# A change to a kernel

A Trainium2 kernel in Tile for eight cores. Each change is traced through the code before it is run; then its result is given, and at the end why.

## The inputs

From the reference program:

~~~python
D_MODEL = 1024
BATCH = 1
SEQ = 1024
DEPTH = 1
MIX_WIDTH = D_MODEL
GLA_WIDTH = MIX_WIDTH // 2
CONV_WIDTH = MIX_WIDTH - GLA_WIDTH
GLA_HEADS = 4
GLA_DV = GLA_WIDTH // GLA_HEADS
GLA_DK = GLA_DV // 2
GLA_KEY_WIDTH = GLA_HEADS * GLA_DK
GATE_RANK = 16
GATE_TAU = 16.0
CHUNK = 64
CONV_GROUPS = 8
CONV_K = 3
D_FF = 2816
EPS = 1e-6
SPLIT_SIZES = (GLA_KEY_WIDTH,
               GLA_KEY_WIDTH,
               GLA_WIDTH,
               GLA_WIDTH,
               GATE_RANK,
               CONV_WIDTH,
               CONV_WIDTH,
               CONV_WIDTH)
SPLIT_POINTS = tuple(int(v) for v in np.cumsum(SPLIT_SIZES)[:-1])
PROJ_WIDTH = int(sum(SPLIT_SIZES))
kernel_name = "hymba_style_gla_shortconv_macaron"
_drawn_inputs = setup_float32
def setup_float32(seed: int = 0) -> dict:
    key = jax.random.key(0)
    ks = jax.random.split(key, 20)
    f32 = jnp.float32
    def nrm(k, shape, fan_in):
        return jax.random.normal(k, shape, f32) * (fan_in ** -0.5)
    def gain(k, shape):
        return 1.0 + 0.02 * jax.random.normal(k, shape, f32)
    return {
        "x": jax.random.normal(ks[0], (BATCH, SEQ, D_MODEL), f32),
        "ffn1_norm": gain(ks[1], (DEPTH, D_MODEL)),
        "ffn1_w_gate": nrm(ks[2], (DEPTH, D_MODEL, D_FF), D_MODEL),
        "ffn1_w_up": nrm(ks[3], (DEPTH, D_MODEL, D_FF), D_MODEL),
        "ffn1_w_down": nrm(ks[4], (DEPTH, D_FF, D_MODEL), D_FF),
        "mix_norm": gain(ks[5], (DEPTH, D_MODEL)),
        "w_in": nrm(ks[6], (DEPTH, D_MODEL, PROJ_WIDTH), D_MODEL),
        "w_a2": nrm(ks[7], (DEPTH, GATE_RANK, GLA_KEY_WIDTH), GATE_RANK),
        "b_a": 0.01 * jax.random.normal(ks[8], (DEPTH, GLA_KEY_WIDTH), f32),
        "gla_out_norm": gain(ks[9], (DEPTH, GLA_DV)),
        "conv_w": nrm(ks[10], (DEPTH, CONV_K, CONV_WIDTH), CONV_K),
        "w_out": nrm(ks[11], (DEPTH, MIX_WIDTH, D_MODEL), MIX_WIDTH),
        "ffn2_norm": gain(ks[12], (DEPTH, D_MODEL)),
        "ffn2_w_gate": nrm(ks[13], (DEPTH, D_MODEL, D_FF), D_MODEL),
        "ffn2_w_up": nrm(ks[14], (DEPTH, D_MODEL, D_FF), D_MODEL),
        "ffn2_w_down": nrm(ks[15], (DEPTH, D_FF, D_MODEL), D_FF),
        "final_norm": gain(ks[16], (D_MODEL,)),
    }
def setup_float32(seed=0):
    import zlib
    import numpy as np
    out = dict(_drawn_inputs(seed))
    spreads = {}
    factors = {'ffn1_norm': 4.558,
     'b_a': 23.446,
     'gla_out_norm': 34.388,
     'ffn2_norm': 8.0,
     'final_norm': 8.177}
    for name, (base, spread) in spreads.items():
        noise = np.random.default_rng([zlib.crc32(name.encode()), seed]).standard_normal(out[name].shape)
        drawn = base * np.exp(spread * noise) if base else spread * noise
        out[name] = __import__('jax').numpy.asarray(drawn.astype(out[name].dtype))
    for name, factor in factors.items():
        out[name] = (out[name] * factor).astype(out[name].dtype)
    return out
def setup_inputs():
    return {k: jnp.asarray(v).astype(jnp.bfloat16) for k, v in setup_float32(0).items()}
~~~

## The kernel

This version passes the check below. Parts that the changes do not touch are left out, as marked.

~~~python
import contextlib
import ml_dtypes
import numpy as np
import concourse.bass as bass
from concourse import mybir
from concourse.replica_groups import get_cc_xor_peer_info
ALL = ("core_a", "core_b", "hbm")
BF = mybir.dt.bfloat16
F32 = mybir.dt.float32
ACT = mybir.ActivationFunctionType
OP = mybir.AluOpType
AX = mybir.AxisListType
G8 = [list(range(8))]
D, S, FF = 1024, 1024, 2816
TOK = 128
EPS = 1e-6
DEPTH = 3
FW = FF // 2
NF = FW // 128
NPC = (FW + 255) // 256
NG = 6
PAYW = 128 + 2
GROUPS = (6, 4, 1)
BUFS = {"gu": 10, "wd": 3}
def input_shard_spec():
    return {
        "x": (None, ("core_a", "core_b"), None),
        "ffn1_w_gate": (None, None, ("hbm",)),
        "ffn1_w_up": (None, None, ("hbm",)),
        "ffn1_w_down": (None, ("hbm",), None),
        "ffn2_w_gate": (None, None, ("hbm",)),
        "ffn2_w_up": (None, None, ("hbm",)),
        "ffn2_w_down": (None, None, ("hbm",)),
        "final_norm": (("hbm",),),
    }
def _tables():
    c1 = np.zeros((128, 129), np.float32)
    cum = np.zeros((128, NG, 128), np.float32)
    mask = np.zeros((128, 4, 128), np.float32)
    j = np.arange(128)
    c1[:, 128] = 1.0
    for i in range(128):
        m = (i // 16) * 16 + 7
        blk = ((j > m) & (j <= i)).astype(np.float32) - ((j > i) & (j <= m)).astype(np.float32)
        c1[:, i] = j > i
        cum[:, 0, i] = -blk
        cum[:, 4, i] = blk
        cum[:, 5, i] = j <= i
        for n, s in enumerate((64, 32, 16)):
            base = (i // (2 * s)) * 2 * s
            ref = base + s - 1
            if i > ref:
                cum[:, 1 + n, i] = (j > ref) & (j <= i)
                mask[:, 1 + n, i] = (j >= base) & (j <= ref)
            else:
                cum[:, 1 + n, i] = (j > i) & (j <= ref)
        mask[:, 0, i] = (j // 16 == i // 16) & (j <= i)
    return c1 / 16.0, cum / 16.0, mask
def _rank_tables():
    t = np.zeros((8, 80), np.float32)
    for p in range(8):
        for a in range(p):
            t[p, a * 8 + a + 1 : a * 8 + p] = 1.0
            t[p, 64 + a] = 1.0
        if p:
            t[p, 72 + p - 1] = 1.0
    return t
def kernel(tc, ins, outs):
    nc = tc.nc
    out = outs[0]
    c1_np, cum_np, mask_np = _tables()
    bf = lambda a: np.ascontiguousarray(a.astype(ml_dtypes.bfloat16))
    id_d = nc.inline_tensor(bf(np.eye(128, dtype=np.float32)), name="ident_table")
    tab_d = nc.inline_tensor(
        bf(np.concatenate([cum_np.reshape(128, -1), mask_np.reshape(128, -1), c1_np], axis=1)), name="mixer_tables"
    )
    rank_d = nc.inline_tensor(_rank_tables(), name="rank_tables")
    with contextlib.ExitStack() as st:
        const = st.enter_context(tc.sbuf_pool(name="const", bufs=1))
        work = st.enter_context(tc.sbuf_pool(name="work", bufs=2))
        wring = st.enter_context(tc.sbuf_pool(name="wring", bufs=1))
        psum = st.enter_context(tc.psum_pool(name="psum", bufs=1))
        turn = [0]
        def ps(shape, name, dt=F32):
            turn[0] += 1
            tag, bufs = (("m", 3), ("m", 3), ("m", 3), ("n", 2), ("n", 2))[turn[0] % 5]
            return psum.tile(shape, dt, name=name, tag=tag, bufs=bufs)
        def psm(shape, name, dt=F32):
            return psum.tile(shape, dt, name=name, tag="m", bufs=3)
        def psx(shape, name, dt=F32):
            return psum.tile(shape, dt, name=name, tag="x", bufs=1)
        ident = const.tile([128, 128], BF, name="ident")
        tab = const.tile([128, (NG + 4) * 128 + 129], BF, name="tab")
        cum = tab[:, 0 : NG * 128]
        mask = tab[:, NG * 128 : (NG + 4) * 128].rearrange("p (a b) -> p a b", a=4)
        c1 = tab[:, (NG + 4) * 128 :]
        rt = const.tile([128, 80], F32, name="rt")
        mhalf = const.tile([128, 8], F32, name="mhalf")
        warmt = const.tile([128, 128], BF, name="warmt")
        xx = work.tile([128, 2 * D], BF, name="xx", bufs=1)
        xs = [xx[:, i * D : i * D + D] for i in range(2)]
        core = {}
        res = const.tile([128, D], F32, name="res")
        vrow = const.tile([36, 128], BF, name="vrow")
        vcol = const.tile([128, 36], F32, name="vcol")
        wa = const.tile([128, 8, 16], BF, name="wa")
        wa2 = const.tile([16, 256], BF, name="wa2")
        ba = const.tile([128, 256], BF, name="ba")
        go = const.tile([128, 128], BF, name="go")
        gf = const.tile([128, 512], BF, name="gf")
        hM = [const.tile([128, 2, m, 128], BF, name=f"hM{i}") for i, m in enumerate(GROUPS)]
        dg = const.tile([128, 12, 128], BF, name="dg")
        big = const.tile([128, 8 * D], BF, name="big")
        yg = big[:].rearrange("p (s r d) -> p s r d", s=2, r=8)
        tiles = {}
        hR = []
        queue = []
        free = dict(BUFS, hold=0)
        def want(key, tag, emit):
            queue.append((key, tag, emit))
        def pump():
            while queue and (queue[0][1] is None or free[queue[0][1]] > 0):
                key, tag, emit = queue.pop(0)
                if tag is None:
                    emit(None)
                    continue
                free[tag] -= 1
                if tag == "hold":
                    emit(None)
                    continue
                t = wring.tile([128, 4096], BF, name=f"w_{tag}", tag=tag, bufs=BUFS[tag])
                emit(t)
                tiles[key] = t
        def done(*keys):
            for k in keys:
                tiles.pop(k)
                free["wd" if k[0] == "wd" else "gu"] += 1
            pump()
        flight = []
        holds = []
        scr = const.tile([1, 2], BF, name="scr")
        def wait_for(later_, earlier):
            tc.add_manual_dep(
                later_.ins,
                earlier.ins.name,
                mybir.DependencyInfo(mybir.DependencyClass.Sync, mybir.DependencyReason.DATA),
                reason="order of the DMAs",
            )
        def wdma(dst, src):
            ins_ = nc.sync.dma_start(out=dst, in_=src)
            on = [flight[-DEPTH]] if len(flight) >= 7 else []
            for i in on + holds:
                wait_for(ins_, i)
            holds.clear()
            flight.append(ins_)
        def release(*instructions):
            holds.extend(instructions)
            free["hold"] += 1
            pump()
        def gu_view(n, p, t):
            w = min(256, FW - p * 256)
            return t[:, 0 : 16 * w].rearrange("p (w k c) -> p w k c", w=2, k=8)
        def load_gu(n, p, parts=1):
            def emit(t):
                v = gu_view(n, p, t)
                w = v.shape[-1]
                for i, nm in enumerate(("gate", "up")):
                    src = ins[f"ffn{n}_w_{nm}"][0].rearrange("(k p) f -> p k f", p=128)
                    cuts = (0, 2, 4, 8) if parts == 2 and i == 0 else range(0, 9, 8 // parts)
                    for k, e in zip(cuts, cuts[1:]):
                        wdma(v[:, i, k:e, :], src[:, k:e, p * 256 : p * 256 + w])
            want(("gu", n, p), "gu", emit)
        def load_wd(n, q):
            def emit(t):
                v = t[:].rearrange("p (k d) -> p k d", k=4)
                f1 = min(q * 4 + 4, FW // 128)
                src = ins[f"ffn{n}_w_down"][0].rearrange("(k p) d -> p k d", p=128)
                for f in range(q * 4, f1, 2):
                    e = min(f + 2, f1)
                    rest.append(lambda f=f, e=e: wdma(v[:, f - q * 4 : e - q * 4, :], src[:, f:e, :]))
                rest.pop(0)()
            rest = []
            want(("wd", n, q), "wd", emit)
            return lambda: want(None, None, lambda _: rest.pop(0)())
        def load_wd2(q):
            def emit(t):
                v = t[:].rearrange("p (k d) -> p k d", k=8)
                for a, b in (((0, 4), (4, 8)), ((8, NF), (NF, 16)), ((16, 19), (19, 22)))[q]:
                    row = core["own"] * FW if a < NF else core["own"] * -FW + FW
                    row = row + (a % NF) * 128
                    src = ins["ffn2_w_down"][0, bass.ds(row, (b - a) * 128), :]
                    wdma(v[:, a - 8 * q : b - 8 * q, :], src.rearrange("(k p) d -> p k d", p=128))
            want(("wd", 2, q), "wd", emit)
        w_in = ins["w_in"][0].rearrange("(k p) c -> p k c", p=128)
        def load_in(key, c0):
            def emit(t):
                v = t[:].rearrange("p (k c) -> p k c", k=8)
                split = key in ("v", "b")
                cuts = (0, 2, 4, 8) if split else (0, 4, 8)
                parts = [lambda k=k, e=e: wdma(v[:, k:e, :], w_in[:, k:e, c0 : c0 + 512]) for k, e in zip(cuts, cuts[1:])]
                if split:
                    parts.pop(0)()
                    rest.extend(parts)
                else:
                    for part in parts:
                        part()
            rest = []
            want((key,), "gu", emit)
            if key in ("v", "b"):
                want(None, "hold", lambda _: [part() for part in rest])
        def load_out(q):
            def emit(t):
                src = ins["w_out"][0].rearrange("(k p) d -> p k d", p=128)
                v = t[:].rearrange("p (k d) -> p k d", k=4)
                for k in (0, 2):
                    wdma(v[:, k : k + 2, :], src[:, q * 4 + k : q * 4 + k + 2, :])
            want(("wo", q), "gu", emit)
        def small_loads(_):
            nc.sync.dma_start(out=tab[:], in_=tab_d[:])
            nc.sync.dma_start(out=wa[:], in_=w_in[:, :, 1536:1552])
            nc.sync.dma_start(out=wa2[:], in_=ins["w_a2"][0])
            nc.sync.dma_start(out=ba[:], in_=ins["b_a"][0:1, :].to_broadcast([128, 256]))
            nc.sync.dma_start(out=go[:], in_=ins["gla_out_norm"][0:1, :].to_broadcast([128, 128]))
            nc.sync.dma_start(out=rt[:], in_=rank_d[bass.ds(core["pid"], 1), :].to_broadcast([128, 80]))
        def read_core(_):
            core["pid"] = nc.partition_id()
            core["own"] = core["pid"] % 2
        def late_loads(_):
            nc.sync.dma_start(
                out=gf[:], in_=ins["final_norm"].rearrange("(o d) -> o d", o=1).to_broadcast([128, 512])
            )
        def ffn_loads(n):
            for p in range(NPC):
                load_gu(n, p, 2 if n == 1 and p == 0 else 1)
                if n == 1 and p == 0:
                    want(None, None, read_core)
                if n == 1 and p in (3, 4):
                    more()
                if n == 1 and p in (2, 3, 5):
                    more = load_wd(n, (p - 1) // 2)
            if n == 1:
                more()
            else:
                for q in range(3):
                    load_wd2(q)
        ffn_loads(1)
        want(None, None, small_loads)
        for key, c0 in (("qk", 0), ("v", 512), ("u", 1552), ("c", 2576), ("g", 1024), ("b", 2064)):
            load_in(key, c0)
        load_out(1)
        load_out(0)
        def rsqrt_mean(dst, src, n):
            w = dst.shape[-1]
            m = work.tile([128, w], F32, name="rs_m")
            mv = m[:] if len(src.shape) == 2 else m[:].rearrange("p (a b) -> p a b", a=src.shape[1])
            nc.vector.tensor_scalar(mv, src, 1.0 / n, EPS, OP.mult, OP.add)
            nc.gpsimd.tensor_tensor(dst, m[:], mhalf[:, 0:w], OP.pow)
        def bc(rb, n):
            return rb[:].rearrange("p (o t) -> p o t", o=1).to_broadcast([128, n, 128])
        def hi_lo(r, w):
            hi = work.tile([128, w], BF, name="r_hi")
            lo = work.tile([128, w], BF, name="r_lo")
            nc.vector.tensor_copy(hi[:], r)
            nc.vector.tensor_tensor(lo[:], r, hi[:], OP.subtract)
            return hi, lo
        def spread(hl, name):
            w = hl[0].shape[-1]
            pb = psx([128, w * 128], "pb")
            for i in range(w):
                for j, h in enumerate(hl):
# ... lines 271 to 277 left out
            rb = const.tile([128, w * 128], F32, name=f"rb_{name}")
            nc.scalar.copy(rb[:], pb[:])
            return rb
        opened = []
        def exchange(outs_, sems, stream):
            close()
            cm = tc.collective(replica_groups=G8, shared_outs=outs_, sems=sems, stream=stream)
            cc = cm.__enter__()
            opened.append([cm, cc, 0])
        def close():
            while opened:
                opened.pop()[0].__exit__(None, None, None)
        def next_sem():
            o = opened[-1]
            o[2] += 1
            return o[1], o[1].sems[o[2] - 1]
        def swap(dst, src):
            cc, sem = next_sem()
            for arm in tc.SwitchCoreId([mybir.EngineType.Pool]):
                peer = get_cc_xor_peer_info(arm.logical, 1, node_id_4=arm.node_id_4)
                cc.remote_dma(
                    dst,
                    src(arm.logical % 2) if callable(src) else src,
                    remote_sem=sem,
                    pid=peer.peer_pid,
                    routing_id=peer.peer_routing_id,
                    dma_engine_mask=peer.peer_dma_mask,
                )
                cc.wait_inc(sem, bin(peer.peer_dma_mask).count("1"), acquire=[dst])
        def gather(dst, src):
            cc, sem = next_sem()
            inc = cc.remote_dma_broadcast_einops(dst, src, remote_sem=sem, repeat="R p f -> S p R f")
            cc.wait_inc(sem, inc, acquire=[dst])
        def glu(pg, rb, dst, shape):
            gu = work.tile([128, 2, *shape], F32, name="gu", bufs=3)
            nc.vector.tensor_tensor(gu[:], pg, rb, OP.mult)
            sl = work.tile([128, *shape], F32, name="sl")
            nc.scalar.activation(sl[:], gu[:, 0], ACT.Silu)
            return lambda: nc.vector.tensor_tensor(dst, sl[:], gu[:, 1], OP.mult)
        def conv_diag(n):
            nc.gpsimd.tensor_scalar(dg[:, n, :], ident[:], vcol[:, 24 + n : 25 + n], 0.0, OP.mult, OP.add)
        def ffn_pair(xT, rb_of):
            n, nf = 1, NF
            def hP(f):
                g = 0 if f < 6 else 1 if f < 10 else 2
                return hM[g][:, :, f - (0, 6, 10)[g], :]
            acc = []
            oth = [psum.tile([128, 512], F32, name=f"oth{h}", tag="n", bufs=2) for h in range(2)]
            def down(dst, ft, side, h):
                w = tiles["wd", n, ft // 4][:].rearrange("p (k d) -> p k d", k=4)
                nc.tensor.matmul(
                    dst[h][:],
                    lhsT=hP(ft)[:, side, :],
                    rhs=w[:, ft % 4, h * 512 : (h + 1) * 512],
                    start=ft == 0,
                    stop=ft == nf - 1,
                )
            def gu_pair(pg, w, c, i, ks):
                for k in ks:
                    nc.tensor.matmul(
                        pg[:, i, :],
                        lhsT=w[:, i, k, c : c + 128],
                        rhs=xT[k // 2][:, k % 2, :],
                        start=k == 0,
                        stop=k == 7,
                    )
            snd = work.tile([128, D], BF, name="snd", tag="xbn", bufs=2)
            rcv = work.tile([128, D], BF, name="rcv", bufs=1)
            exchange([rcv[:]], 1, "pp")
            late = []
            last = []
            for f in range(nf):
                w = gu_view(n, f // 2, tiles["gu", n, f // 2])
                c = (f % 2) * 128
                if f == 0:
                    pgs = [
                        psum.tile([128, 2, 256], F32, name="pg", tag=f"acc{ff}", bufs=1) for ff in range(2)
# ... lines 355 to 366 left out
                for ff in {5: (0,), 6: (1,), 7: (2, 3), 8: (4, 5), 9: (6,), 10: (7,)}.get(f, ()):
                    for h in range(2):
                        down(oth, ff, 1, h)
                late.append((f, pg))
                if f >= 1:
                    rb = rb_of()
                    last += [
                        glu(
                            pp[:].rearrange("p i (s t) -> p i s t", s=2),
                            rb[:].rearrange("p (o s t) -> p o s t", o=1, s=2).to_broadcast([128, 2, 2, 128]),
                            hP(ff),
                            [2, 128],
                        )
                        for ff, pp in late
                    ]
                    while len(last) > (f < nf - 1):
                        last.pop(0)()
                    late = []
                if f == 3:
                    pvc = psx([128, 36], "pvc", BF)
                    nc.tensor.transpose(pvc[:], vrow[:], ident[0:36, 0:36])
                    nc.vector.tensor_copy(vcol[:, 8:36], pvc[:, 8:36])
                elif 4 <= f < 10:
                    conv_diag(2 * f - 8)
                    conv_diag(2 * f - 7)
                    if f == 6:
                        nc.gpsimd.tensor_copy(res[:], xx[:, bass.ds(core["own"] * D, D)])
                if f % 2 == 1 or f == nf - 1:
                    done(("gu", n, f // 2))
            for h in range(2):
                acc.append(psum.tile([128, 512], F32, name=f"acc{h}", tag=f"acc{h}", bufs=1))
                down(oth, nf - 3, 1, h)
            for f in range(3):
                down(acc, f, 0, 0)
            for f in (nf - 2, nf - 1):
                for h in range(2):
                    down(oth, f, 1, h)
            nc.scalar.preload_act_table_set("natural_log_exp_and_others")
            sent = [
                nc.scalar.copy(snd[:, 0:512], oth[0][:]),
                nc.vector.tensor_copy(snd[:, 512:1024], oth[1][:]),
            ]
            swap(rcv[:], snd[:])
            release(*sent)
            for f in range(3, nf):
                down(acc, f, 0, 0)
            for h in range(2):
                sl = slice(h * 512, h * 512 + 512)
                later.append(
                    lambda sl=sl: nc.vector.scalar_tensor_tensor(res[:, sl], rcv[:, sl], 0.5, res[:, sl], OP.mult, OP.add)
                )
            later.pop(0)()
            hooks = yield acc[0]
            for f in range(nf):
                down(acc, f, 0, 1)
                if f == 2:
                    later.pop(0)()
                if f in (4, 7):
                    hooks.pop(0)()
            for q in range(3):
                done(("wd", n, q))
            yield acc[1]
        def ffn2(xT, xTo, hooks, rs, rs_o, ys):
            n = 2
            def down(acc, kt, slot, c0, c):
                w = tiles["wd", n, kt // 8][:].rearrange("p (k d) -> p k d", k=8)
                i = kt % NF
                g = 0 if i < 6 else 1 if i < 10 else 2
                nc.tensor.matmul(
                    acc[:, 0:c],
                    lhsT=(hM if kt < NF else hR)[g][:, slot, i - (0, 6, 10)[g], :],
                    rhs=w[:, kt % 8, c0 : c0 + c],
                    start=kt == 0,
                    stop=kt == 21,
                )
            def regions(p):
                return [(i, f) for i in range(2) for f in range(min(2, NF - 2 * p))]
            def gu_mm(pg, p, src, ks, first, last, which=(0, 1)):
                w = gu_view(n, p, tiles["gu", n, p])
                rg = [a for a in regions(p) if a[0] in which]
                for i, f in rg:
                    for k in ks:
                        nc.tensor.matmul(
                            pg[:, i, f, :],
                            lhsT=w[:, i, k, f * 128 : (f + 1) * 128],
                            rhs=src[:, k, :],
                            start=first(i, f, k),
                            stop=last(i, f, k),
                        )
            def act(p, pg, rb, side):
                m = min(2, NF - 2 * p)
                g = 0 if p < 3 else 1 if p < 5 else 2
                o = 2 * p - (0, 6, 10)[g]
                own = core["own"]
                slot = own if side == 0 else own * -1 + 1
                dst = hM[g][:, bass.ds(slot, 1), o : o + m, :].rearrange("p s m t -> p (s m) t")
                r = rb[:].rearrange("p (a b t) -> p a b t", a=1, b=1).to_broadcast([128, 2, m, 128])
                return glu(pg[:, :, 0:m, :], r, dst, [m, 128])
            pgs = [ps([128, 2, 2, 128], "pg") for _ in range(2)]
            for p, i, h in ((0, 0, 0), (0, 1, 0), (1, 0, 0), (0, 0, 1), (0, 1, 1), (1, 0, 1), (1, 1, 0), (1, 1, 1)):
                gu_mm(
# ... lines 468 to 480 left out
            def drain(n):
                while len(steps) > n:
                    steps.pop(0)()
            rb = rs()
            for pp, g in late:
                steps.append(act(pp, g, rb, 0))
            pg = ps([128, 2, 2, 128], "pg")
            gu_mm(pg, 2, xT, *whole)
            steps.append(act(2, pg, rb, 0))
            drain(2)
            rbo = None
            for p in range(NPC):
                if p < 2:
                    pg = psum.tile([128, 2, 2, 128], F32, name="pg", tag=f"acc{p}", bufs=1)
                else:
                    pg = ps([128, 2, 2, 128], "pg")
                gu_mm(pg, p, xTo, *whole)
                if p == 0:
# ... lines 499 to 519 left out
            acc = [psum.tile([128, 512], F32, name=f"accE{q}", tag=f"acc{q}", bufs=1) for q in range(2)]
            for kt in order[:12]:
                for q in range(2):
                    down(acc[q], kt, 0, 256 * q, 256)
            for q in range(2):
                for kt in order[12:]:
                    down(acc[q], kt, 0, 256 * q, 256)
                yield 0, acc[q][:, 0:256], 256 * q
            for c0, c in ((0, 256), (256, 128), (384, 128)):
                t = psm([128, 512], "accO")
                for kt in order:
                    down(t, kt, 1, c0, c)
                yield 1, t[:, 0:c], c0
            done(*[("gu", n, p) for p in range(NPC)])
            done(*[("wd", n, q) for q in range(3)])
        def finish(acc, h, scale, xbn, xT, gcol, name, other):
            hooks = []
            for qt in range(2):
                c0 = h * 512 + qt * 256
                nc.vector.scalar_tensor_tensor(
                    xbn[:, c0 : c0 + 256],
                    acc[:, qt * 256 : qt * 256 + 256],
                    scale,
                    res[:, c0 : c0 + 256],
# ... lines 544 to 546 left out
                def hook(qt=qt, c0=c0):
                    pt = ps([128, 2, 128], "pt", BF)
                    k0 = c0 // 128
                    for k in range(2):
# ... lines 551 to 561 left out
                    if qt == 1:
                        def update():
                            sl = slice(h * 512, h * 512 + 512)
                            nc.vector.scalar_tensor_tensor(res[:, sl], acc[:], scale, res[:, sl], OP.mult, OP.add)
                        later.append(update)
                        if other is not None:
                            swap(other[:, 4 * h : 4 * h + 4, :], xT[:, 4 * h : 4 * h + 4, :])
                hooks.append(hook)
            sq = work.tile([128, 512], BF, name="sq")
            nc.scalar.activation(
                sq[:], xbn[:, h * 512 : h * 512 + 512], ACT.Square, accum_out=ssn[name][:, h : h + 1]
            )
            return hooks
        later = []
        ssn = {k: const.tile([128, 4], F32, name=f"ssn_{k}") for k in "abc"}
        def row_r(name, n=2):
            ss = work.tile([128, 1], F32, name="ss2")
            nc.vector.reduce_sum(ss[:], ssn[name][:, 0:n], axis=AX.X)
            r = const.tile([128, 1], F32, name=f"r_{name}")
            rsqrt_mean(r[:], ss[:], D)
            return r
        def win(key):
            return tiles[(key,)][:].rearrange("p (k c) -> p k c", k=8)
        def proj4(xT, key, rng=range(4), pt=None):
            w = win(key)
            if pt is None:
                pt = ps([128, 4, 128], f"p_{key}")
            for t in rng:
                for k in range(8):
                    nc.tensor.matmul(
                        pt[:, t, :], lhsT=w[:, k, t * 128 : (t + 1) * 128], rhs=xT[:, k, :], start=k == 0, stop=k == 7
                    )
            return pt
        def proj_tok(xT, key):
            w = win(key)
            pt = ps([128, 512], f"p_{key}")
            for k in range(8):
                nc.tensor.matmul(pt[:], lhsT=xT[:, k, :], rhs=w[:, k, :], start=k == 0, stop=k == 7)
            return pt
        def mixer(xT, hooks, xTo, ro2):
            gat = work.tile([128, 8, PAYW], F32, name="gat", bufs=1)
            gat2 = work.tile([128, 8, 4], F32, name="gat2", bufs=1)
            exchange([gat[:], gat2[:]], 2, "mix")
            pa = psx([16, 128], "pa")
            wq = win("qk")
            pqk = ps([128, 4, 128], "p_qk")
            for h in range(2):
                ks = range(4 * h, 4 * h + 4)
                for k in ks:
                    nc.tensor.matmul(pa[:], lhsT=wa[:, k, :], rhs=xT[:, k, :], start=k == 0, stop=k == 7)
                for t in range(4):
# ... lines 613 to 622 left out
                    if h == 1 and t == 0:
                        asb = work.tile([16, 128], BF, name="asb", bufs=1)
                        nc.scalar.copy(asb[:], pa[:])
                        r = row_r("a")
                    if h == 1 and t == 1:
                        hl = hi_lo(r[:], 1)
                        pz = ps([128, 256], "pz")
                        nc.tensor.matmul(pz[:], lhsT=asb[:], rhs=wa2[:], start=True, stop=True)
            z = work.tile([128, 256], F32, name="z", bufs=1)
            nc.vector.scalar_tensor_tensor(z[:], pz[:], r[:], ba[:], OP.mult, OP.add)
            az = work.tile([128, 256], F32, name="az", bufs=1)
            nc.vector.scalar_tensor_tensor(az[:], z[:], -1.0, z[:], OP.mult, OP.min)
            rb = spread(hl, "mix")
            m = work.tile([128, 256], F32, name="m", bufs=1)
# ... lines 637 to 641 left out
            rsq = const.tile([128, 128], F32, name="rsq")
            nc.gpsimd.tensor_tensor(rsq[:], rb[:], rb[:], OP.mult)
            lg = work.tile([128, 256], BF, name="lg", bufs=1)
            nc.vector.tensor_tensor(lg[:], m[:], az[:], OP.subtract)
            kk = work.tile([128, 2, 128], BF, name="kk", bufs=1)
            q = work.tile([128, 2, 128], BF, name="q", bufs=1)
# ... lines 648 to 650 left out
            pay = work.tile([128, PAYW], F32, name="pay", bufs=1)
            pe1 = ps([128, 2, 129], "pe1")
            for hp in range(2):
                nc.tensor.matmul(
                    pe1[:, hp, :], lhsT=lg[:, hp * 128 : (hp + 1) * 128], rhs=c1, start=True, stop=True
                )
            E1 = work.tile([128, 2, 128], BF, name="E1", bufs=1)
            nc.scalar.activation(E1[:], pe1[:, :, 0:128], ACT.Exp)
            nc.scalar.copy(pay[:, 128:130], pe1[:, :, 128])
            v = work.tile([128, 512], BF, name="v", bufs=1)
            nc.scalar.activation(v[:], pv[:], ACT.Copy, scale=r[:])
            done(("v",))
            ke1 = work.tile([128, 2, 128], BF, name="ke1", bufs=1)
            nc.vector.tensor_tensor(ke1[:], E1[:], kk[:], OP.mult)
            pu = proj4(xT, "u", range(2), psum.tile([128, 4, 128], F32, name="pu", tag="acc0", bufs=1))
            pkt = ps([128, 2, 128], "pkt", BF)
            for hp in range(2):
                nc.tensor.transpose(pkt[:, hp, :], ke1[:, hp, :], ident[:])
            kt = work.tile([128, 2, 128], BF, name="kt", bufs=1)
            nc.vector.tensor_copy(kt[:], pkt[:])
            later.pop(0)()
            proj4(xT, "u", range(2, 3), pu)
            pst = [ps([128, 256], f"pst{hp}") for hp in range(2)]
            for hp in range(2):
                nc.tensor.matmul(
# ... lines 676 to 686 left out
            t1 = work.tile([128, 4, 128], F32, name="t1", bufs=1)
# ... lines 688 to 691 left out
            W = work.tile([128, 2, 8], BF, name="W", bufs=1)
            def rank_weights():
                lw = work.tile([128, 2, 8, 8], F32, name="lw", bufs=1)
                for hp in range(2):
                    nc.gpsimd.tensor_tensor(
                        lw[:, hp, :, :],
                        rt[:, 0:64].rearrange("p (a b) -> p a b", a=8),
# ... lines 699 to 701 left out
                for n in (4, 2, 1):
                    nc.gpsimd.tensor_tensor(
                        lw[:, :, :, 0:n], lw[:, :, :, 0:n], lw[:, :, :, n : 2 * n], OP.add
                    )
                ls = work.tile([128, 2, 8], F32, name="ls", bufs=1)
                nc.scalar.activation(ls[:], lw[:, :, :, 0], ACT.Exp)
                nc.gpsimd.tensor_tensor(
                    W[:],
                    ls[:],
# ... lines 711 to 713 left out
            def weigh(hp, eng):
                eng.tensor_tensor(
                    sw[:, hp, 0:7, :],
                    gs[:, 0:7, hp, :],
                    W[:, hp, 0:7].rearrange("p (r o) -> p r o", o=1).to_broadcast([128, 7, 128]),
                    OP.mult,
                )
            E = big[:, 4096:5632].rearrange("p (h g t) -> p h g t", h=2, g=NG)
            qe = work.tile([128, 2, 5, 128], BF, name="qe", bufs=1)
            ke = work.tile([128, 2, 4, 128], BF, name="ke", bufs=1)
            def decays(hp, a):
                pe = ps([128, 3, 128], "pe")
                nc.tensor.matmul(
                    pe[:].rearrange("p a b -> p (a b)"),
                    lhsT=lg[:, hp * 128 : (hp + 1) * 128],
                    rhs=cum[:, a * 128 : (a + 3) * 128],
                    start=True,
                    stop=True,
                )
                nc.scalar.activation(E[:, hp, a : a + 3, :], pe[:], ACT.Exp)
            def mul_e(dst, src, hp, a, n):
                nc.vector.tensor_tensor(
                    dst[:, hp, :, :],
                    E[:, hp, a : a + n, :],
                    src[:, hp, :].rearrange("p (o t) -> p o t", o=1).to_broadcast([128, n, 128]),
                    OP.mult,
                )
# ... lines 741 to 743 left out
            pc = proj4(xT, "c", range(4), psum.tile([128, 4, 128], F32, name="pc", tag="acc1", bufs=1))
            rank_weights()
            weigh(1, nc.gpsimd)
            for hp in range(2):
                mul_e(ke, kk, hp, 0, 4)
                mul_e(qe, q, hp, 1, 5)
            uc = work.tile([128, 4, 130], BF, name="uc", bufs=1)
            nc.vector.tensor_tensor(uc[:, :, 2:130], t1[:], pc[:], OP.mult)
            pay2 = work.tile([128, 4], F32, name="pay2", bufs=1)
# ... lines 753 to 755 left out
            done(("c",))
            nc.sync.dma_start(out=scr[:, 0:1], in_=gat2[0:1, 0, 0:1].bitcast(BF)[:, 0:1])
            ffn_loads(2)
            want(None, None, late_loads)
            pump()
            P = big[:, 0:2048].rearrange("p (h n t) -> p h n t", h=4, n=4)
            pbf = const.tile([128, 2, 4, 128], BF, name="pbf")
            def scores(hp):
                pS = [ps([128, 4, 128], "pS") for _ in range(2)]
                for n, (ki, qi) in enumerate(((0, 3), (1, 0), (2, 1), (3, 2))):
                    for o in (0, 64):
                        nc.tensor.matmul(
                            pS[o // 64][:, n, :],
                            lhsT=ke[o : o + 64, hp, ki, :],
                            rhs=qe[o : o + 64, hp, qi, :],
                            start=True,
                            stop=True,
                        )
                return pS
            pS = scores(0)
            for i in range(2):
                nc.vector.tensor_tensor(P[:, i, :, :], pS[i][:], mask, OP.mult)
            pS = scores(1)
            for i in range(2):
# ... lines 780 to 782 left out
            for i in range(2):
                nc.vector.tensor_tensor(P[:, 2 + i, :, :], pbf[:, i], mask, OP.mult)
            weigh(0, nc.vector)
            sgl = big[:, 5632:6656].bitcast(F32)
            nc.scalar.activation(sgl, pg[:], ACT.Silu, scale=r[:])
            done(("g",))
            sgg = work.tile([128, 4, 128], F32, name="sgg", bufs=1)
            nc.gpsimd.tensor_tensor(
                sgg[:],
                sgl.rearrange("p (a b) -> p a b", a=4),
                go[:].rearrange("p (o b) -> p o b", o=1).to_broadcast([128, 4, 128]),
                OP.mult,
            )
            po = [ps([128, 2, 128], f"po{i}") for i in range(2)]
            for h in range(4):
                for n in range(4):
# ... lines 799 to 807 left out
                    for o in (0, 64):
                        nc.tensor.matmul(
                            po[o // 64][:, hp, :],
                            lhsT=qe[o : o + 64, hp, 4, :],
                            rhs=sw[o : o + 64, hp, rr, :],
                            start=False,
                            stop=rr == 6 and hp == 0,
                        )
            on = work.tile([128, 4, 128], BF, name="on", bufs=1)
            sso = work.tile([128, 4], F32, name="sso", bufs=1)
            for h in range(4):
                sq = work.tile([128, 128], BF, name="sqo")
                nc.scalar.activation(sq[:], po[h % 2][:, h // 2, :], ACT.Square, accum_out=sso[:, h : h + 1])
            hl2 = work.tile([128, 8, 8], F32, name="hl2", bufs=1)
            nc.vector.tensor_tensor(
                hl2[:],
                gat2[:].bitcast(BF),
                rt[:, 72:80].rearrange("p (r o) -> p r o", o=1).to_broadcast([128, 8, 8]),
                OP.mult,
            )
            hs = work.tile([128, 8], F32, name="hs", bufs=1)
            nc.vector.reduce_sum(hs[:], hl2[:].rearrange("p r c -> p c r"), axis=AX.X)
            nc.vector.tensor_copy(uc[:, :, 0:2], hs[:].rearrange("p (a b) -> p a b", a=4))
            for i in range(2):
                nc.vector.tensor_tensor(
                    on[:].rearrange("p (a b) c -> p b a c", b=2)[:, i],
                    po[i][:],
                    sgg[:].rearrange("p (a b) c -> p b a c", b=2)[:, i],
                    OP.mult,
                )
            pb_ = [ps([128, 4, 128], "p_b") for _ in range(2)]
            proj4(xT, "b", range(1), pb_[0])
            pcv = ps([128, 4, 128], "pcv")
            for t4 in range(4):
                for t in range(3):
                    nc.tensor.matmul(
                        pcv[:, t4, :],
                        lhsT=dg[:, t * 4 + t4, :],
                        rhs=uc[:, t4, t : t + 128],
                        start=t == 0,
                        stop=t == 2,
                    )
            proj4(xT, "b", range(1, 2), pb_[0])
            proj4(xT, "b", range(2, 4), pb_[1])
            ro = work.tile([128, 4], F32, name="ro", bufs=1)
            rsqrt_mean(ro[:], sso[:], 128)
            cv = big[:, 6656:7680].bitcast(F32).rearrange("p (a b) -> p a b", a=4)
            nc.vector.tensor_tensor(cv[:], pcv[:], bc(rb, 4), OP.mult)
            ozT = work.tile([128, 8, 128], BF, name="ozT", bufs=1)
            nc.vector.tensor_tensor(ozT[:, 4:6, :], cv[:, 0:2], pb_[0][:, 0:2], OP.mult)
            done(("b",))
            dr = work.tile([128, 4, 128], BF, name="dr", bufs=1)
            for h in range(2):
                nc.vector.tensor_scalar(dr[:, h, :], ident[:], ro[:, h : h + 1], None, OP.mult)
            nc.vector.tensor_tensor(ozT[:, 6:8, :], cv[:, 2:4], pb_[1][:, 2:4], OP.mult)
            for h in range(2, 4):
                nc.scalar.activation(dr[:, h, :], ident[:], ACT.Copy, scale=ro[:, h : h + 1])
            acc = [psum.tile([128, 512], F32, name=f"acc{h}", tag=f"acc{h}", bufs=1) for h in range(2)]
            def outp(t, h):
                w = tiles["wo", t // 4][:].rearrange("p (k d) -> p k d", k=4)
                nc.tensor.matmul(
                    acc[h][:],
                    lhsT=ozT[:, t, :],
                    rhs=w[:, t % 4, h * 512 : (h + 1) * 512],
                    start=t == 4,
                    stop=t == 3,
                )
            for t in (4, 5):
                outp(t, 0)
            for i in range(2):
                pt = ps([128, 2, 128], "pto")
                for h in range(2):
                    nc.tensor.matmul(
# ... lines 881 to 889 left out
            for t in range(4):
                outp(t, 0)
            hooks = yield acc[0]
            for t in (5, 6, 7, 0, 1, 2, 3):
                outp(t, 1)
# ... lines 895 to 897 left out
            done(("wo", 0))
            yield acc[1]
        E_ = mybir.EngineType
        with tc.manual_schedule(engines={E_.PE, E_.Activation, E_.DVE, E_.Pool, E_.SP}):
# ... lines 902 to 904 left out
            nc.scalar.dma_start(out=ident[:], in_=id_d[:])
            nc.gpsimd.dma_start(out=vrow[0:8, :], in_=ins[rows[0]][0].rearrange("(k p) -> k p", p=128))
            for i in range(2):
                nc.sync.dma_start(out=xs[i], in_=ins["x"][0, i * 128 : (i + 1) * 128, :])
            nc.scalar.preload_act_table_set("silu_and_others")
            pump()
# ... lines 911 to 914 left out
            ssx = const.tile([128, 2], F32, name="ssx")
            xTp = [const.tile([128, 2, 256], BF, name=f"xTp{j}") for j in range(4)]
            pvc = psx([128, 8], "pvc", BF)
            nc.tensor.transpose(pvc[:], vrow[0:8, :], ident[0:8, 0:8])
            nc.vector.tensor_copy(vcol[:, 0:8], pvc[:])
            pts = [[], []]
            def turn_x(i):
                for k in range(8):
                    if k == 0 or k == 4 or (i == 1 and k == 2):
                        t = psum.tile([128, 4, 128], BF, name=f"pts{i}{k}", tag="nm"[i], bufs=2 + i)
                    pts[i].append(t[:, k % (2 if i == 1 and k < 4 else 4), :])
                    nc.tensor.transpose(pts[i][k], xs[i][:, k * 128 : k * 128 + 128], ident[:])
                    if k % 2 == 1:
                        c = 2 if i == 1 and k < 4 else 4
                        pts[i][k // 2 * 2] = t[:, (k - 1) % c : (k - 1) % c + 2, :]
# ... lines 930 to 949 left out
            sqx = [work.tile([128, D], BF, name="sqx", tag="xbn", bufs=2) for _ in range(2)]
# ... lines 951 to 954 left out
            rx = work.tile([128, 4], F32, name="rx")
# ... lines 956 to 965 left out
            def rb1():
                if "f1" not in rbs:
                    rbs["f1"] = spread(hlx, "f1")
                return rbs["f1"]
            def stage(gen, scale, name, gcol, other=None):
                xbn = work.tile([128, D], BF, name="xbn", bufs=2)
                xTn = work.tile([128, 8, 128], BF, name="xT", bufs=2)
                hooks = finish(next(gen), 0, scale, xbn, xTn, gcol, name, other)
                hooks = finish(gen.send(hooks), 1, scale, xbn, xTn, gcol, name, other)
                for _ in gen:
                    pass
                return xTn, hooks
            xT1, hooks = stage(ffn_pair(xTp, rb1), 0.5, "a", 8)
            xTo = work.tile([128, 8, 128], BF, name="xTo", bufs=1)
            ro2 = const.tile([128, 1], F32, name="ro2")
            xT2, hooks = stage(mixer(xT1, hooks, xTo, ro2), 1.0, "b", 16, xTo)
            rp = work.tile([128, 2 * 512], F32, name="rp", tag="gat", bufs=1)
            hR.extend(
                work.tile([128, 2, m, 128], BF, name=f"hR{i}", tag=f"hR{i}" if i else "xx", bufs=1)
                for i, m in enumerate(GROUPS)
            )
            rr = work.tile([128, 512], F32, name="rr", tag="rcv", bufs=1)
            sg = [const.tile([128, 8, 2 + i], F32, name=f"sg{i}") for i in range(2)]
            ssy = [const.tile([128, 2 + i], F32, name=f"ssy{i}") for i in range(2)]
            eps = const.tile([128, 1], F32, name="eps")
            nc.vector.memset(eps[:], EPS)
            def rs():
                r = row_r("b")
                swap(ro2[:], r[:])
                rb = spread(hi_lo(r[:], 1), "f2")
                while later:
                    later.pop(0)()
                return rb
            def ys():
                exchange([rr[:], *[t[:] for t in hR], yg, *[t[:] for t in sg]], 11, "ys")
                swap(rr[:], lambda par: res[:, (1 - par) * 512 : (1 - par) * 512 + 512])
            def rs_o():
                return spread(hi_lo(ro2[:], 1), "f2o")
            def out_rows(slot):
                ss = work.tile([128, 4], F32, name="ssf")
                nc.vector.reduce_sum(ss[:], sg[slot][:].rearrange("p (a r) q -> p a (r q)", a=4), axis=AX.X)
                rt_ = work.tile([128, 4], F32, name="rtf")
                nc.scalar.activation(rt_[:], ss[:], ACT.Sqrt, scale=1.0 / D, bias=eps[:])
                r = work.tile([128, 4], F32, name="rf")
                nc.vector.reciprocal(r[:], rt_[:])
                for a in range(4):
                    y = yg[:, slot, 2 * a : 2 * a + 2, :].rearrange("p r d -> p (r d)")
                    nc.vector.tensor_scalar(y, y, r[:, a : a + 1], None, OP.mult)
                    row = a * 256 + slot * 128
                    yield nc.sync.dma_start(out=out[0, row : row + 128, :], in_=y)
            stores = out_rows(0)
            o = core["own"]
            for n, (slot, acc, c0) in enumerate(ffn2(xT2, xTo, hooks, rs, rs_o, ys)):
                if n == 0:
                    nc.scalar.preload_act_table_set("sqrt_and_others")
                    nc.gpsimd.tensor_copy(rp[:, bass.ds(o * 512, 512)], res[:, bass.ds(o * 512, 512)])
                    nc.gpsimd.tensor_copy(rp[:, bass.ds(o * -512 + 512, 512)], rr[:])
                c = acc.shape[-1]
                sl = slice(slot * 512 + c0, slot * 512 + c0 + c)
                yt = work.tile([128, 256], BF, name="y", bufs=4)
                y = yt[:, 0:c]
                nc.vector.scalar_tensor_tensor(rp[:, sl], acc, 0.5, rp[:, sl], OP.mult, OP.add)
                last = nc.vector.tensor_tensor(y, rp[:, sl], gf[:, c0 : c0 + c], OP.mult)
                sq = work.tile([128, 512], BF, name="sq")
# ... lines 1030 to 1042 left out
~~~

## The check

Each version is built for the chip and then run in the instruction-level simulator with its race detector on. The run must end, and the outputs must be finite and agree with the reference within bounds. A version can fail by a data race, a semaphore race, a deadlock, NaN or inf, wrong values, a read of memory that it has not written, or a refusal by the build. The simulator fills memory that was never written with NaN and refuses most reads of bytes that still belong to an earlier tile. Tile gives a tile its slot at its first write; tiles of one tag take their slots in the order in which the code first writes them, while other ready work may be reordered; a deadlock over slots is found when the kernel is built.

## Change 1, to the kernel above

~~~diff
--- before.py
+++ after.py
@@ -55,7 +55,7 @@
             else:
                 cum[:, 1 + n, i] = (j > i) & (j <= ref)
         mask[:, 0, i] = (j // 16 == i // 16) & (j <= i)
-    return c1 / 16.0, cum / 16.0, mask
+    return c1, cum, mask
 def _rank_tables():
     t = np.zeros((8, 80), np.float32)
     for p in range(8):
@@ -72,7 +72,8 @@
     bf = lambda a: np.ascontiguousarray(a.astype(ml_dtypes.bfloat16))
     id_d = nc.inline_tensor(bf(np.eye(128, dtype=np.float32)), name="ident_table")
     tab_d = nc.inline_tensor(
-        bf(np.concatenate([cum_np.reshape(128, -1), mask_np.reshape(128, -1), c1_np], axis=1)), name="mixer_tables"
+        np.concatenate([cum_np.reshape(128, -1), c1_np, mask_np.reshape(128, -1)], axis=1).astype(np.int8),
+        name="mixer_tables",
     )
     rank_d = nc.inline_tensor(_rank_tables(), name="rank_tables")
     with contextlib.ExitStack() as st:
@@ -92,8 +93,10 @@
         ident = const.tile([128, 128], BF, name="ident")
         tab = const.tile([128, (NG + 4) * 128 + 129], BF, name="tab")
         cum = tab[:, 0 : NG * 128]
-        mask = tab[:, NG * 128 : (NG + 4) * 128].rearrange("p (a b) -> p a b", a=4)
-        c1 = tab[:, (NG + 4) * 128 :]
+        NS = NG * 128 + 129
+        c1 = tab[:, NG * 128 : NS]
+        mask = tab[:, NS:].rearrange("p (a b) -> p a b", a=4)
+        tab8 = work.tile([128, 2048], mybir.dt.int8, name="tab8", tag="sgg", bufs=1)
         rt = const.tile([128, 80], F32, name="rt")
         mhalf = const.tile([128, 8], F32, name="mhalf")
         warmt = const.tile([128, 128], BF, name="warmt")
@@ -216,7 +219,7 @@
                     wdma(v[:, k : k + 2, :], src[:, q * 4 + k : q * 4 + k + 2, :])
             want(("wo", q), "gu", emit)
         def small_loads(_):
-            nc.sync.dma_start(out=tab[:], in_=tab_d[:])
+            nc.sync.dma_start(out=tab8[:, 0 : NS + 512], in_=tab_d[:])
             nc.sync.dma_start(out=wa[:], in_=w_in[:, :, 1536:1552])
             nc.sync.dma_start(out=wa2[:], in_=ins["w_a2"][0])
             nc.sync.dma_start(out=ba[:], in_=ins["b_a"][0:1, :].to_broadcast([128, 256]))
@@ -396,8 +399,9 @@
             for h in range(2):
                 acc.append(psum.tile([128, 512], F32, name=f"acc{h}", tag=f"acc{h}", bufs=1))
                 down(oth, nf - 3, 1, h)
-            for f in range(3):
-                down(acc, f, 0, 0)
+            down(acc, 0, 0, 0)
+            nc.gpsimd.tensor_scalar(tab[:, 0:NS], tab8[:, 0:NS], 1.0 / 16.0, None, OP.mult)
+            nc.gpsimd.tensor_copy(tab[:, NS:], tab8[:, NS : NS + 512])
             for f in (nf - 2, nf - 1):
                 for h in range(2):
                     down(oth, f, 1, h)
@@ -408,7 +412,7 @@
             ]
             swap(rcv[:], snd[:])
             release(*sent)
-            for f in range(3, nf):
+            for f in range(1, nf):
                 down(acc, f, 0, 0)
             for h in range(2):
                 sl = slice(h * 512, h * 512 + 512)
@@ -837,7 +841,7 @@
                 )
             pb_ = [ps([128, 4, 128], "p_b") for _ in range(2)]
             proj4(xT, "b", range(1), pb_[0])
-            pcv = ps([128, 4, 128], "pcv")
+            pcv = psx([128, 4, 128], "pcv")
             for t4 in range(4):
                 for t in range(3):
                     nc.tensor.matmul(
~~~

### Trace

1. The diff, hunk by hunk.
- Hunk 1: `_tables` returns `c1, cum, mask` without the division by 16.
- Hunk 2: `tab_d` becomes int8, column order cum, c1, mask; shape [128, 1409].
- Hunk 3: `NS = NG * 128 + 129`; the views `c1` and `mask` of `tab` change places; new SBUF tile `tab8`, [128, 2048] int8, pool `work`, tag "sgg", bufs=1.
- Hunk 4: the SP DMA in `small_loads` writes `tab8[:, 0 : NS + 512]` instead of `tab`.
- Hunk 5: the early `down(acc, f, 0, 0)` loop shrinks to f = 0; two GpSimd instructions fill `tab` from `tab8`.
- Hunk 6: the later loop runs `range(1, nf)`; bank `acc0`.
- Hunk 7: `pcv` moves from `ps` to `psx` (tag "x", bufs=1); `turn` advances once less.

2. Table values and columns. NS = 6·128 + 129 = 897, NS + 512 = 1409, and `tab` is (6+4)·128 + 129 = 1409 wide. The DRAM table holds 768 cum columns, 129 c1 columns, 512 mask columns. The views give cum 0:768, c1 768:897, mask 897:1409 as 4 × 128; both sides agree. Do the entries survive int8? `blk` is in {-1, 0, 1} and everything else in {0, 1}, so the cast is exact. Columns 0:897 are multiplied by 1/16, which covers cum and c1, the two tables divided before; ±0.0625 is exact in bf16. The mask is copied unscaled, as before. `tab` ends with the same numbers as in the old version.

3. Operand legality. The DMA goes int8 to int8, so there is no cast; the Trainium skill ("DMA: Bandwidth & Descriptors") ties a casting DMA to GpSimd, and this plain copy may stay on SP. `tab8[:, 897:1409]` starts at byte 897 and `tab[:, 897:]` at byte 1794 of its tile. The Trainium skill ("SBUF — State Buffer") requires a start at a multiple of the element size and lets a 1-byte dtype start anywhere; 1794 is a multiple of 2. Both GpSimd instructions use SBUF only, 128 partitions from partition 0. Whether GpSimd `tensor_scalar` and `tensor_copy` accept an int8 input with a bf16 output, and whether the form with `None` as second scalar is accepted there, the Trainium skill does not say; the printed GpSimd `tensor_scalar` in `conv_diag` uses two operations on bf16. This stays open.

4. Is `tab8` written before it is read? The DMA must be traced before hunk 5's reads. `ffn_loads(1)` queues: gu0, read_core, gu1, gu2, wd0, gu3, rest of wd0, wd1, gu4, rest of wd1, gu5, wd2, rest of wd2. That uses 6 of 10 "gu" slots and 3 of 3 "wd" slots, so nothing blocks. `want(None, None, small_loads)` follows with tag None, which `pump` emits at once. The `pump()` after `preload_act_table_set("silu_and_others")` therefore emits the DMA before `ffn_pair` starts. The reads cover 0:897 and 897:1409, exactly the bytes written; bytes 1409:2048 are never read. Tile tracks the DMA write against the GpSimd reads on the tile `tab8`.

5. Is `tab` written before it is read? The printed readers are `rhs=c1` in `pe1`, `rhs=cum[...]` in `decays` and `mask` in the `P` products, all in `mixer`, traced after `stage(ffn_pair(...))` returns. The two new writes cover 0:1409 together. Lines of `spread` are left out; the printed part does not name `tab`.

6. The tag "sgg". `tab8` takes 2048 bytes per partition; `sgg` is 4·128·4 = 2048 bytes, same pool, bufs=1, default tag its name. SBUF does not grow. First writes in code order: `tab8` by the DMA, later `sgg` by a GpSimd `tensor_tensor` in `mixer`. Can `sgg` block on the slot for ever? The last readers of `tab8` are the two new instructions, ahead of that `tensor_tensor` on the same queue, and they need only the DMA. `tab8` is the first user of the tag, so its DMA has no slot to wait for on SP. No cycle forms.

7. Neighbours on GpSimd. Before the new pair come `conv_diag` and the `res` copy; after it comes the `remote_dma` in `swap(rcv[:], snd[:])`. The pair needs the table DMA, which sits on SP behind the FFN1 weight DMAs, and what `wait_for` adds to those is waits on earlier weight DMAs. The hold that `release(*sent)` lifts is queued after `small_loads`, in `load_in("v", ...)`, and `sent` comes from ScalarE and VectorE. The swap can be delayed, not blocked. The two writes touch disjoint columns of `tab`, and neither reads what the other wrote.

8. The accumulation into `acc[0]`. Matmul order now: oth0 ft 8, oth1 ft 8, acc0 ft 0 (`start=True`), oth ft 9 and 10, then acc0 ft 1..10 with `stop` at 10. All eleven terms are present once. The Trainium skill ("PSUM — Partial Sum Buffer") says a first matmul clears the written-bits of its own bank only; `oth` uses the two "n" banks, and ft 9 and 10 carry `start=False`. The tiles `("wd", 1, 0)` and `hP(1)`, `hP(2)` are still held, since `done(("wd", n, q))` comes at the end. The removed loop held only matmuls, no manual waits.

9. `pcv` in tag "x". Size 4·128·4 = 2048 bytes, one bank; the total stays 3 + 2 + 1 + 2 = 8 banks. The previous printed "x" tiles are `pa`, read by the `asb` copy, and `pb` of `spread(hl, "mix")`, read by `nc.scalar.copy(rb[:], pb[:])`; both readers precede `pcv`. The next is `pb` in `rs()`, long after `cv` reads `pcv`. Each t4 group runs t = 0, 1, 2 to its end before the next start, so no open group is cleared.

10. The shifted rotation. `turn % 5` gives m for 0, 1, 2 and n for 3, 4. Old sequence: po0, po1, pb0, pb1, pcv took five consecutive turns, all five slots; now four turns. Later calls shift by one, and every call remains in a five-step cycle of tags, so a `pto` tile likely takes the slot of the `ps` tile five calls back. For `pto` 0 that is the tile before po0, a `pS` or the `g` projection, read earlier; for `pto` 1 it is po0, read by `on`. In `ffn2`, could two live tiles need one slot? `pgs` 0 and 1, hook tiles `pt` and the p = 2 `pg` are live across at most a few calls; the number of hook calls in between is in left-out lines 468 to 480. `psm` for `accO` is first written after the gate/up tiles have had their `act` emitted, as `down` reads `hM`. The printed lines show no tile that stays live for five calls.

11. Weighing. Values, columns, first writes, slot order and accumulation flags all close on printed lines. The riskiest new access is the GpSimd read of `tab8` in a slot shared with `sgg`; it is closed by `nc.sync.dma_start(out=tab8[:, 0 : NS + 512], in_=tab_d[:])`, emitted at the first `pump()`, and by `sgg` being first written later on the same queue. Two items remain possible but not shown: a refusal of int8 input on GpSimd (step 3), met first at build, and a slot cycle from the shifted rotation in unprinted `ffn2` lines (step 10). Neither follows from the printed code, so the forecast is that the version passes.

Verdict before the run: it passes the check (chance of passing: 72 in 100).

### Result

The version passed the check.

## Why change 1 passed

A near version deadlocked:

~~~text
concourse.bass_interp.DeadlockException: Deadlock detected!
Tile rcv_273 (needed by I-275, InstRemoteDMABroadcastHostgenTriggerAnt from kernel.py::288) is waiting for a slot of tag 'rcv' (without tag= or offset=, a tile's tag is its name) of pool 'work' (bufs=1); all of that tag's slots are held by tab8_108.
If the tiles on a line above must be live at the same time, raise bufs= for their tag or give some of them another tag.
Core 0, ins I-276, InstRegisterAlu from kernel.py::288 deadlocked waiting for instruction I-275, InstRemoteDMABroadcastHostgenTriggerAnt from kernel.py::288 to start in instruction I-276
[cut]
~~~

From that version to this one:

~~~diff
--- before.py
+++ after.py
@@ -97,5 +97,5 @@
         c1 = tab[:, NG * 128 : NS]
         mask = tab[:, NS:].rearrange("p (a b) -> p a b", a=4)
-        tab8 = work.tile([128, (NG + 4) * 128 + 129], mybir.dt.int8, name="tab8", tag="rcv", bufs=1)
+        tab8 = work.tile([128, 2048], mybir.dt.int8, name="tab8", tag="sgg", bufs=1)
         rt = const.tile([128, 80], F32, name="rt")
         mhalf = const.tile([128, 8], F32, name="mhalf")
@@ -220,5 +220,5 @@
             want(("wo", q), "gu", emit)
         def small_loads(_):
-            nc.sync.dma_start(out=tab8[:], in_=tab_d[:])
+            nc.sync.dma_start(out=tab8[:, 0 : NS + 512], in_=tab_d[:])
             nc.sync.dma_start(out=wa[:], in_=w_in[:, :, 1536:1552])
             nc.sync.dma_start(out=wa2[:], in_=ins["w_a2"][0])
@@ -402,5 +402,5 @@
             down(acc, 0, 0, 0)
             nc.gpsimd.tensor_scalar(tab[:, 0:NS], tab8[:, 0:NS], 1.0 / 16.0, None, OP.mult)
-            nc.gpsimd.tensor_copy(tab[:, NS:], tab8[:, NS:])
+            nc.gpsimd.tensor_copy(tab[:, NS:], tab8[:, NS : NS + 512])
             for f in (nf - 2, nf - 1):
                 for h in range(2):
~~~

The fragile place is the tag of `tab8`, which borrows a one-slot tag of pool `work`. The rule comes from the check's description and the near version's message: with `bufs=1` the next tile of a tag waits until the holder is released. `tab8` takes the slot at the `small_loads` DMA and holds it until the two GpSimd instructions late in `ffn_pair` have read it.

With `tag="rcv"` the message says `rcv_273`, needed by I-275, waited for a slot and "all of that tag's slots are held by tab8_108". The message places I-275 at line 288, which by the printed numbering (line 285 of the kernel above plus the three lines added before it) is `cc = cm.__enter__()` in `exchange`. The call that passes `rcv` is `exchange([rcv[:]], 1, "pp")`, traced before the `f` loop and so ahead of the readers of `tab8`; I-276 waited on I-275. The rest of the message is cut, so the closing of the cycle on the GpSimd queue is likely, not shown. In the original kernel `rcv` was the first tile of its tag and found the slot free.

The line that keeps it right is `tag="sgg"`: the next tile of that tag is first written by `nc.gpsimd.tensor_tensor(sgg[:], ...)` in `mixer`, after both readers. The tile is now 2048 bytes wide, so the slices `tab8[:, 0 : NS + 512]` and `tab8[:, NS : NS + 512]` keep write and reads to the same 1409 bytes. The int8 GpSimd conversion on a chip: not run.

The trace in hindsight. The forecast was right. Step 6 decided it: `tab8` is the first user of tag "sgg", and its last readers precede the first write of `sgg`.

The result settles, for the build and the simulator, the doubt of step 3 (int8 input and the `None` form on GpSimd) and that of step 10 (the shifted `ps` rotation).

Step 10 rested on left-out lines of `ffn2` and of the mixer for which tile each `pto` displaces. Steps 5 and 9 rested on the left-out part of `spread` and listed printed users only. Step 7 did not name the instructions that `exchange` itself emits, and the near version's message points at one of them, from `cc = cm.__enter__()`.

To carry over. When a new staging tile borrows a `bufs=1` tag, check that its last reader is traced before the first instruction that needs the next tile of that tag. For a buffer passed in `shared_outs`, check against the opening of the collective, not only the later `swap`.
